# A change to a kernel

A Trainium2 kernel in raw Bass. Each change is traced through the code before it is run; then its result is given, and at the end why.

## The inputs

From the reference program:

~~~python
D_MODEL = 1024
BATCH = 1
SEQ = 128
DEPTH = 1
DEC_BATCH = 1
DEC_SEQ = 1024
PAST_LEN = 128
GRID_W = 64
MLA_HEADS = 4
MLA_NOPE = 128
MLA_ROPE = 64
MLA_QK = MLA_NOPE + MLA_ROPE
MLA_V = 128
Q_RANK = 512
KV_RANK = 256
ROPE_AXIS = MLA_ROPE // 2
ROPE_BASE = 10000.0
Q_BLOCK = 128
RET_HEADS = 4
RET_DK = 128
RET_DV = 128
RET_CHUNK = 128
IN_SIZES = (Q_RANK, KV_RANK, MLA_ROPE, RET_HEADS * RET_DK, RET_HEADS * RET_DK, RET_HEADS * RET_DV, RET_HEADS * RET_DV)
IN_DIM = Q_RANK + KV_RANK + MLA_ROPE + 2 * RET_HEADS * RET_DK + 2 * RET_HEADS * RET_DV
MIX_DIM = MLA_HEADS * MLA_V + RET_HEADS * RET_DV
PEER_HEADS = 8
PEER_QDIM = 256
PEER_HALF = PEER_QDIM // 2
N_KEYS = 128
N_EXPERTS = N_KEYS * N_KEYS
PEER_TOPK = 16
PEER_BLOCK = 128
EPS = 1e-6
kernel_name = "hybrid_mla_retention_peer_diffusion_step"
~~~

The reference program's inputs, by name, type and shape:

~~~text
x_prompt: float32 [1, 128, 1024]
x_sample: float32 [1, 1024, 1024]
c: float32 [1, 1024]
cache_ckv: float32 [1, 1, 128, 256]
cache_krope: float32 [1, 1, 128, 64]
state_ret: float32 [1, 1, 2, 4, 128, 128]
c_ctx: float32 [1024]
w_ada: float32 [1, 1024, 6144]
b_ada: float32 [1, 6144]
norm1_w: float32 [1, 1024]
w_in: float32 [1, 1024, 2880]
q_norm_w: float32 [1, 512]
w_uq: float32 [1, 512, 768]
kv_norm_w: float32 [1, 256]
w_ukv: float32 [1, 256, 1024]
q_head_norm_w: float32 [1, 192]
k_head_norm_w: float32 [1, 192]
ret_decay_logit: float32 [1, 2, 4]
ret_gn_w: float32 [1, 512]
w_out: float32 [1, 1024, 1024]
norm2_w: float32 [1, 1024]
w_pq: float32 [1, 1024, 2048]
sub_keys1: float32 [1, 128, 128]
sub_keys2: float32 [1, 128, 128]
u_table: float32 [1, 16384, 1024]
v_table: float32 [1, 16384, 1024]
~~~

## The kernel

This version passes the check below. Parts that the changes do not touch are left out, as marked.

~~~python
import itertools
import numpy as np
import concourse.bass as bass
from concourse import mybir
from contextlib import ExitStack
F32 = mybir.dt.float32
F32R = mybir.dt.float32r
U16 = mybir.dt.uint16
U32 = mybir.dt.uint32
BF16 = mybir.dt.bfloat16
F16 = mybir.dt.float16
ALU = mybir.AluOpType
ACT = mybir.ActivationFunctionType
AX = mybir.AxisListType
P = 128
D = 1024
KD = D // P
TILES = 9
CTX = TILES
T = TILES * P
HEADS = 4
NOPE, ROPE, QK = 128, 64, 192
Q_RANK, KV_RANK = 512, 256
Z_ATT = Q_RANK + KV_RANK + ROPE
Z_RET = 4 * HEADS * P
IN_DIM = Z_ATT + Z_RET
CHUNK = 320
CUT = 3 * CHUNK - Z_ATT
# ... lines 29 to 64 left out
def rope_constants():
    nf = ROPE // 4
    freqs = np.power(np.float32(10000.0), -np.arange(nf, dtype=np.float32) / np.float32(nf)).astype(np.float32)
    t = np.arange(8 * P)
    out = np.zeros((TILES + 1, P, 2, ROPE), np.float32)
    out[:, :, 0] = 1.0
    for axis, pos in enumerate((t // GRID_W, t % GRID_W)):
        ang = pos.astype(np.float32)[:, None] * freqs
        cos, sin = np.cos(ang).astype(np.float32), np.sin(ang).astype(np.float32)
        at = axis * 2 * nf
# ... lines 75 to 79 left out
        self.eng, self.sem, self.base, self.n = eng, sem, 0, 0
# ... lines 81 to 105 left out
    def sb(self, name, shape, dt=F32):
        return self.stack.enter_context(self.nc.sbuf_tensor(name, shape, dt))
    def ps(self, name, shape, dt=F32):
        return self.stack.enter_context(self.nc.psum_tensor(name, shape, dt))
def stage_modulation(nc, sem, m, keep, a):
# ... lines 111 to 137 left out
        sem(x) for x in ("sig_done", "cond_full", "sc_ready", "ada_hi_full", "ada_lo_full", "unit_done", "rows_done", "post_done"))
    gate_full, gate_kept, mod_done = sem("gate_full"), sem("gate_kept"), sem("mod_done")
    dve_a, act_a, lg_ready, ln_in, ln_out, rel_done = (
        sem(x) for x in ("dve_a", "act_a", "lg_ready", "ln_in", "ln_out", "rel_done"))
    ss, rms, rec, xn_full, turned, modulated_full, hi_full, lo_full = (
        sem(x) for x in ("first_ss", "first_rms", "first_rec", "first_xn", "first_turned", "first_mod", "first_hi", "first_lo"))
# ... lines 144 to 148 left out
    at = lambda c: ORDER[c // 2] * D + c % 2 * 512
    with nc.Block() as block:
        @block.sync
        def _(sp):
            def load(u):
                wait_count(sp, ada_lo_full, u - DEPTH + 1)
                c, half = u // 2, u % 2
                sp.dma_start(wada[u % DEPTH][:], wv[:, half * KU:(half + 1) * KU, at(c):at(c) + 512]).then_inc(raw_in[u % DEPTH], 16)
# ... lines 157 to 178 left out
        def _(pool):
            for q in range(4):
                part, raw = slice(q * KP, (q + 1) * KP), keep.w_raw[q % 2]
# ... lines 182 to 187 left out
        def _(pe):
            def unit(u):
                c, half, s = u // 2, u % 2, u % 2
                pe.wait_ge(ada_lo_full, u + 1)
                if half == 0:
                    wait_count(pe, rows_done, c - 1)
                for k in range(KU):
                    kk = half * KU + k
# ... lines 196 to 303 left out
        def _(act):
# ... lines 305 to 308 left out
            nc.scalar.activation(dk[:, 0, :], dk[:, 0, :], ACT.Exp, scale=-1.0).then_inc(ln_in, 1)
            act.wait_ge(ln_out, 1)
            nc.scalar.activation(dk[:, 4, :], dk[:, 1, :], ACT.Ln).then_inc(act_a, 1)
            def upper(u):
                act.wait_ge(raw_in[u % DEPTH], u // DEPTH * 16 + 16)
                wait_count(act, unit_done, u - 1)
                nc.scalar.activation(wa_hi[u % 2][:], wada[u % DEPTH][:], ACT.Copy).then_inc(ada_hi_full, 1)
            def squares(t):
                act.wait_ge(x_in[t], 16)
                nc.scalar.activation(hT[:].rearrange("p k c -> p (k c)"), xt[t], ACT.Square, accum_out=st[t][:, 0:1]).then_inc(ss, 1)
                act.wait_ge(ss, t + 1)
                nc.scalar.activation(st[t][:, 1:2], st[t][:, 0:1], ACT.Sqrt, scale=1.0 / D, bias=keep.cols[:, 4:5]).then_inc(rms, 1)
            def modulated(t):
# ... lines 322 to 325 left out
                for k in range(KD):
                    last = nc.scalar.activation(hT[:, k, :], pT[:, k, :], ACT.Identity, scale=keep.mod[:, 0, c, k:k + 1],
                                                bias=keep.mod[:, 1, c, k:k + 1])
                last.then_inc(modulated_full, 1)
            def gates(c):
                part, half = c // 2 - 4, slice(c % 2 * 512, c % 2 * 512 + 512)
                act.wait_ge(gate_full, c - 7)
                act.wait_ge(xn_full, 2)
                nc.scalar.activation(gate_rows[:, part, half], pgate[0:2, c % 2, :], ACT.Copy).then_inc(gate_kept, 1)
# ... lines 335 to 337 left out
            for u in range(UNITS):
                upper(u)
                if u == 1:
                    act.wait_ge(lg_ready, 1)
                    act.wait_ge(const_in, 80)
                    for n, (dirn, col) in enumerate(((0, 0), (1, 1), (0, 2), (1, 3))):
                        nc.scalar.activation(keep.dec[:, n, :], keep.log_decay[:, dirn * 4:dirn * 4 + 4], ACT.Exp, scale=keep.cols[:, col:col + 1])
                    nc.scalar.activation(keep.cdec[:], keep.log_decay[:], ACT.Exp, scale=keep.cols[:, 5:6]).then_inc(rel_done, 1)
# ... lines 346 to 358 left out
def stage_project(nc, sem, m, keep, a):
# ... lines 360 to 381 left out
        sem(x) for x in ("ss_done", "rms_done", "rstd_done", "xn_full", "T_full", "mod_full", "proj_hi_full", "h_full"))
    whi_full, w_full, z_full, z_read, ctx_in, waited = (
        sem(x) for x in ("whi_full", "w_full", "z_full", "z_read", "ctx_in", "split_waited"))
# ... lines 385 to 396 left out
    with nc.Block() as block:
        @block.sync
        def _(sp):
# ... lines 400 to 406 left out
            sp.dma_start(keep.z1[:, CTX, Q_RANK:Q_RANK + KV_RANK], a["cache_ckv"]).then_inc(ctx_in, 16)
            sp.dma_start(keep.z1[:, CTX, Q_RANK + KV_RANK:Z_ATT], a["cache_krope"]).then_inc(ctx_in, 16)
# ... lines 409 to 432 left out
        def _(pool):
            def split(c, s):
# ... lines 435 to 439 left out
                for q in range(PARTS):
                    part, raw = slice(q * KP, (q + 1) * KP), keep.w_raw[q % 2]
# ... lines 442 to 448 left out
        def _(act):
            act.sem_inc(z_read, 3)
            def squares(t):
                s = t % 2
                act.wait_ge(x_in[s], t // 2 * 16)
                nc.scalar.activation(h_hi[t][:].rearrange("p k c -> p (k c)"), xt[s][:], ACT.Square, accum_out=st[s][:, 0:1]).then_inc(ss_done, 1)
                act.wait_ge(ss_done, t + 1)
                nc.scalar.activation(st[s][:, 1:2], st[s][:, 0:1], ACT.Sqrt, scale=1.0 / D, bias=keep.cols[:, 4:5]).then_inc(rms_done, 1)
            def modulated(t):
# ... lines 458 to 462 left out
                for k in range(KD):
                    last = nc.scalar.activation(hT[:, k, :], pT[t % 2][:, k, :], ACT.Identity, scale=keep.mod[:, 0, c, k:k + 1],
                                                bias=keep.mod[:, 1, c, k:k + 1])
                last.then_inc(mod_full, 1)
            def evict(c, t):
                act.wait_ge(z_full, (c + 1) * TILES + t + 1)
                bank = pz[t % 3]
                if isinstance(c, int) and c < 2:
                    nc.scalar.activation(keep.z1[:, t, c * CHUNK:(c + 1) * CHUNK], bank[:, 0:CHUNK], ACT.Copy).then_inc(z_read, 1)
                    return
                if isinstance(c, int):
                    nc.scalar.activation(keep.z1[:, t, 2 * CHUNK:Z_ATT], bank[:, 0:CHUNK - CUT], ACT.Copy)
                    wait_count(act, z_out[t % 3], t // 3 * 16)
                    nc.scalar.activation(zs[t % 3][:, 0:CUT], bank[:, CHUNK - CUT:CHUNK], ACT.Copy).then_inc(z_read, 1)
# ... lines 477 to 480 left out
                nc.scalar.activation(zs[t % 3][:], bank[:, 0:CHUNK], ACT.Copy).then_inc(z_read, 1)
                act.wait_ge(z_read, c * TILES + t + 4)
                act.dma_start(keep.z_dram[t][:, bass.ds(c * CHUNK - Z_ATT, CHUNK)], zs[t % 3][:]).then_inc(z_out[t % 3], 16)
# ... lines 484 to 536 left out
        def _(pe):
# ... lines 538 to 545 left out
            def multiply(c, s, t):
                pe.wait_ge(z_read, c * TILES + t + 1)
                for k in range(KD):
                    for n, (h, w) in enumerate(((h_hi, w_hi), (h_hi, w_lo), (h_lo, w_hi))):
# ... lines 550 to 556 left out
                        if FIRST <= t + 1 < TILES:
                            transposed(t + 1)
                        pe.wait_ge(h_full, t + 1)
                    multiply(c, s, t)
            chunks(pe, chunk)
def stage_qkv(nc, named, m, keep, a):
    sem = lambda x: named("qkv_" + x)
    w_hi, w_lo = m.sb("uq_hi", [P, 4, HEADS * QK], F32R), m.sb("uq_lo", [P, 4, HEADS * QK], F32R)
    w_ukv = m.sb("w_ukv", [P, 2, HEADS * 2 * P])
    w_raw, qncol, kvn, wqh, wkh = keep.w_uq, keep.qncol, keep.kvn, keep.wqh, keep.wkh
    rope = m.sb("rope", [P, TILES + 1, 2, ROPE])
# ... lines 568 to 584 stand in the diff
    q_rest = keep.mix[:].rearrange("p t c -> p (t c)")[:, ALL * (Z_ATT + ROPE):ALL * (Z_ATT + ROPE) + HEADS * ROPE].bitcast(F32R)
    pcq = m.ps("pcq", [P, 4, P])
    pckv = m.ps("pckv", [P, 512])
    pq = m.ps("pq", [P, 2, 512])
    pkv = m.ps("pkv", [P, 2, 512])
    pf = [m.ps(f"pf{i}", [P, 4, P]) for i in range(2)]
    rope_in, ukv_in = sem("rope_in"), sem("ukv_in")
    uq_hi_full, uq_lo_full = sem("uq_hi_full"), sem("uq_lo_full")
    z_squares, z_rms, z_rec, ckvn_full, zT_full = (sem(x) for x in ("z_squares", "z_rms", "z_rec", "ckvn_full", "zT_full"))
    cq_hi_full, cq_lo_full, ckvT_full, q_full, kv_full = (sem(x) for x in ("cq_hi_full", "cq_lo_full", "ckvT_full", "q_full", "kv_full"))
    qs_full, ks_full, v_kept, q_squares, k_squares, q_sum, k_sum, head_sum, head_rms, head_rec = (
        sem(x) for x in ("qs_full", "ks_full", "v_kept", "q_squares", "k_squares", "q_sum", "k_sum", "head_sum", "head_rms", "head_rec"))
    k_ready, qn_done, q_turned, q_ready, kT_full, qT_full, rest_full = (
        sem(x) for x in ("k_ready", "qn_done", "q_turned", "q_ready", "kT_full", "qT_full", "rest_full"))
# ... lines 599 to 605 stand in the diff
        def _(sp):
            sp.dma_start(rope[:], a["rope"]).then_inc(rope_in, 16)
            sp.dma_start(w_ukv[:], a["w_ukv"].rearrange("(k p) n -> p k n", p=P)).then_inc(ukv_in, 16)
# ... lines 609 to 614 stand in the diff
                sp.dma_start(keep.q_dram[t], keep.q_halves[t % 2][:].bitcast(F32)).then_inc(q_out[t % 2], 16)
            sp.wait_ge(cache_out, 32)
            for i in range(2):
                sp.wait_ge(q_out[i], 16 * len(range(i, TILES - 2, 2)))
        @block.gpsimd
        def _(pool):
            def key_rows(t):
                pool.wait_ge(kr_ready, t + 1)
                four = kr.rearrange("p (a b c) -> p a b c", a=2, b=2)
                for b in range(2):
                    last = nc.gpsimd.tensor_copy(k_rows[:, :, b, b * ROPE:(b + 1) * ROPE], four[:, :, b])
                last.then_inc(k_split, 1)
                pool.wait_ge(k_split, t + 1)
                for b in range(2):
                    last = nc.gpsimd.tensor_sub(k_rows[:, :, b, (1 - b) * ROPE:(2 - b) * ROPE], four[:, :, b],
                                                k_rows[:, :, b, b * ROPE:(b + 1) * ROPE].bitcast(F32))
                last.then_inc(k_rows_full, 1)
            def query_rows(t):
                if t >= CTX:
                    return
                pool.wait_ge(q_ready, t + 1)
                wait_count(pool, rest_full, t)
# ... lines 637 to 642 stand in the diff
        @block.scalar
        def _(act):
            def statistics(t):
                if t > CTX:
                    return
                z, s = keep.z1[:, t], st[t % 4]
                if t >= 4:
# ... lines 650 to 657 stand in the diff
            def latent_hi(t):
                if t >= CTX:
                    return
                act.wait_ge(zT_full, t + 1)
                if t >= 2:
                    act.wait_ge(q_full, t - 1)
                for k in range(4):
                    last = nc.scalar.activation(cqT_hi[t % 2][:, k, :], pcq[:, k, :], ACT.Identity, scale=qncol[:, k:k + 1])
                last.then_inc(cq_hi_full, 1)
            def queries(t):
                if t >= CTX:
# ... lines 669 to 673 left out
                nc.scalar.activation(qs[t % 2][:].rearrange("p (b h) c -> p b (h c)", b=2), pq[:, :, 0:2 * QK], ACT.Copy, scale=st[t % 4][:, 5:6]).then_inc(qs_full, 1)
                act.wait_ge(qs_full, t + 1)
                wait_count(act, q_sum, t)
                nc.scalar.activation(q_sq, qs[t % 2][:].rearrange("p h c -> p (h c)"), ACT.Square, scale=QK ** -0.5).then_inc(q_squares, 1)
            def keys(t):
                act.wait_ge(ks_full, t + 1)
                wait_count(act, k_sum, t)
                nc.scalar.activation(k_sq, ks[:].rearrange("p h c -> p (h c)"), ACT.Square, scale=QK ** -0.5).then_inc(k_squares, 1)
                nc.scalar.activation(keep.v[t].rearrange("p (b h v) -> p b h v", b=2, h=2),
                                     pkv[:].rearrange("p b (h c) -> p b h c", h=2)[:, :, :, P:2 * P], ACT.Copy).then_inc(v_kept, 1)
                act.wait_ge(head_sum, t + 1)
                lo = 4 if t == CTX else 0
                nc.scalar.activation(hst[t % 2][:, 1, lo:8], hst[t % 2][:, 0, lo:8], ACT.Sqrt, bias=keep.cols[:, 4:5]).then_inc(head_rms, 1)
            def key_columns(t):
                cols = slice(t * P, (t + 1) * P)
                act.wait_ge(kT_full, t + 1)
                nc.scalar.activation(keep.kn_hi[:, :, cols], pf[0][:], ACT.Copy).then_inc(kn_hi_kept, 1)
                nc.scalar.activation(keep.k_rope[:, :, cols], pf[1][:], ACT.Copy).then_inc(k_rope_kept, 1)
            def query_columns(t):
                if t >= CTX:
                    return
                act.wait_ge(qT_full, t + 1)
                wait_count(act, q_out[t % 2], t // 2 * 16)
                nc.scalar.activation(keep.q_halves[t % 2][:, 0:4], pf[0][:], ACT.Copy).then_inc(qn_hi_kept, 1)
                nc.scalar.activation(keep.q_halves[t % 2][:, 8:12], pf[1][:], ACT.Copy).then_inc(q_rope_kept, 1)
            def query_rest(t):
# ... lines 700 to 706 stand in the diff
            act.wait_ge(keep.uq_in, 16)
            for c in range(2):
                nc.scalar.activation(w_hi[:, 2 * c:2 * c + 2], w_raw[:, 2 * c:2 * c + 2], ACT.Copy).then_inc(uq_hi_full, 1)
            latent_hi(0)
            statistics(2)
            for t in range(-1, ALL):
                if t >= 0:
                    keys(t)
                    query_rest(t - 1)
                queries(t + 1)
# ... lines 717 to 723 left out
        def _(dve):
            def latent_norm(t):
                if t >= CTX:
# ... lines 727 to 729 left out
                nc.vector.reciprocal(s[:, 5:7], s[:, 3:5]).then_inc(z_rec, 1)
                dve.wait_ge(z_rec, t + 1)
                wait_count(dve, zT_full, t)
                if t == 1:
                    dve.wait_ge(cache_out, 32)
                nc.vector.scalar_tensor_tensor(out=ckvn, in0=keep.z1[:, t, Q_RANK:Q_RANK + KV_RANK], scalar=s[:, 6:7],
                                               in1=kvn[:], op0=ALU.mult, op1=ALU.mult).then_inc(ckvn_full, 1)
            def latent_lo(t):
                if t > CTX:
                    return
# ... lines 740 to 746 stand in the diff
                for k in range(4):
                    last = nc.vector.scalar_tensor_tensor(out=cqT_lo[t % 2][:, k, :], in0=pcq[:, k, :], scalar=qncol[:, k:k + 1],
                                                          in1=cqT_hi[t % 2][:, k, :].bitcast(F32), op0=ALU.mult, op1=ALU.subtract)
                last.then_inc(cq_lo_full, 1)
            def rotate(x, cos, sin, m1, m2, done):
                nc.vector.tensor_mul(m1, x, cos)
                x4 = [v.rearrange("p h (a b f) -> p h a b f", a=2, b=2) for v in (x, sin, m2)]
                for b in range(2):
                    last = nc.vector.tensor_mul(x4[2][:, :, :, b], x4[0][:, :, :, 1 - b], x4[1][:, :, :, b])
                last.then_inc(done, 1)
            def query_sum(t):
                if t >= CTX:
# ... lines 759 to 761 left out
                nc.vector.tensor_reduce(hst[t % 2][:, 0, 0:4], by_head(q_sq), AX.X, ALU.add).then_inc(q_sum, 1)
            def query_low(t):
# ... lines 764 to 766 left out
                half = keep.q_halves[t % 2]
                nc.vector.tensor_sub(half[:, 4:8], pf[0][:], half[:, 0:4].bitcast(F32)).then_inc(qn_lo_kept, 1)
            def heads(t):
# ... lines 770 to 772 left out
                nc.vector.tensor_copy(ks[:].rearrange("p (b h) c -> p b h c", b=2),
                                      pkv[:].rearrange("p b (h c) -> p b h c", h=2)[:, :, :, 0:NOPE]).then_inc(ks_full, 1)
# ... lines 775 to 777 left out
                nc.vector.tensor_reduce(h[:, 0, 4:8], by_head(k_sq), AX.X, ALU.add).then_inc(k_sum, 1)
# ... lines 779 to 781 left out
                lo = 4 if t == CTX else 0
# ... lines 783 to 785 left out
                nc.vector.tensor_mul(by_head(kr), km[:, t].unsqueeze(1).to_broadcast([P, HEADS, ROPE]),
                                     h[:, 2, 4:8].unsqueeze(2).to_broadcast([P, HEADS, ROPE])).then_inc(kr_ready, 1)
                for n in range(HEADS):
                    last = nc.vector.scalar_tensor_tensor(out=ks[:, n, :], in0=ks[:, n, :], scalar=h[:, 2, 4 + n:5 + n], in1=wkh[:, 0:NOPE],
                                                          op0=ALU.mult, op1=ALU.mult)
                last.then_inc(k_ready, 1)
                if t != CTX:
# ... lines 793 to 798 left out
                    rotate(qs[t % 2][:, :, NOPE:QK], rope[:, t, 0:1].to_broadcast([P, HEADS, ROPE]), rope[:, t, 1:2].to_broadcast([P, HEADS, ROPE]),
                           by_head(m1), by_head(m2), q_turned)
                    dve.wait_ge(q_turned, t + 1)
                    nc.vector.tensor_add(qr, m1, m2).then_inc(q_ready, 1)
                dve.wait_ge(kn_hi_kept, t + 1)
                cols = slice(t * P, (t + 1) * P)
                nc.vector.tensor_sub(keep.kn_lo[:, :, cols], pf[0][:], keep.kn_hi[:, :, cols].bitcast(F32)).then_inc(kn_lo_kept, 1)
# ... lines 806 to 817 left out
            nc.vector.tensor_mul(weighted, keep.z1[:, :, Q_RANK + KV_RANK:Z_ATT], wkh[:, NOPE:QK].unsqueeze(1).to_broadcast([P, ALL, ROPE])).then_inc(km_done, 1)
# ... lines 819 to 825 left out
            for t in range(ALL):
                heads(t)
        @block.tensor
        def _(pe):
            def latent_turned(t):
                if t > CTX:
                    return
                wait_count(pe, ckvT_full, t)
                wait_count(pe, cq_lo_full, min(t, CTX))
                src = keep.z1[:, CTX, Q_RANK:Q_RANK + KV_RANK]
                if t != CTX:
                    src = ckvn
# ... lines 838 to 840 left out
                for k in range(2):
                    last = nc.tensor.transpose(pckv[:, k * P:(k + 1) * P], src[:, k * P:(k + 1) * P], keep.ident)
                last.then_inc(zT_full, 1)
            def query(t):
                if t >= CTX:
# ... lines 846 to 848 left out
                for b in range(2):
                    cols = slice(b * 2 * QK, (b + 1) * 2 * QK)
                    for k in range(4):
                        for n, (x, w) in enumerate(((cqT_hi, w_hi), (cqT_hi, w_lo), (cqT_lo, w_hi))):
                            last = nc.tensor.matmul(pq[:, b, 0:2 * QK], x[t % 2][:, k, :], w[:, k, cols], start=k == n == 0, stop=k == 3 and n == 2)
                last.then_inc(q_full, 1)
            def key_value(t):
                if t > CTX:
                    return
                pe.wait_ge(ckvT_full, t + 1)
                wait_count(pe, v_kept, t)
                for b in range(2):
                    for k in range(2):
                        last = nc.tensor.matmul(pkv[:, b, :], ckvT[t % 2][:, k, :], w_ukv[:, k, b * 512:(b + 1) * 512], start=k == 0, stop=k == 1)
                last.then_inc(kv_full, 1)
            def turned_keys(t):
                pe.wait_ge(k_ready, t + 1)
                wait_count(pe, qn_lo_kept, min(t, CTX))
                for h in range(HEADS):
                    nc.tensor.transpose(pf[0][:, h, :], ks[:, h, :], keep.ident)
                pe.wait_ge(k_rows_full, t + 1)
                wait_count(pe, rest_kept, min(t, CTX))
                for h in range(HEADS):
                    last = nc.tensor.transpose(pf[1][:, h, :], k_rows[:, h // 2, h % 2, :].bitcast(F32), keep.ident)
                last.then_inc(kT_full, 1)
            def turned_queries(t):
                if t >= CTX:
# ... lines 876 to 878 left out
                for h in range(HEADS):
                    nc.tensor.transpose(pf[0][:, h, :], qs[t % 2][:, h, 0:NOPE], keep.ident)
                pe.wait_ge(q_rows_full, t + 1)
                pe.wait_ge(k_rope_kept, t + 1)
                for h in range(HEADS):
                    last = nc.tensor.transpose(pf[1][:, h, :], q_rows[:, h].rearrange("p a c -> p (a c)").bitcast(F32), keep.ident)
                last.then_inc(qT_full, 1)
            def turned_rest(t):
# ... lines 887 to 889 left out
                for b in range(2):
                    last = nc.tensor.transpose(pf[1][:, b, :], q_rest[:, b * P:(b + 1) * P].bitcast(F32), keep.ident)
# ... lines 892 to 898 left out
            for t in range(ALL):
# ... lines 900 to 905 left out
def stage_attention(nc, sem, m, keep, a):
# ... lines 907 to 916 left out
    SCALE = QK ** -0.5
# ... lines 918 to 926 left out
        sem(x) for x in ("mid_full", "low_full", "last_full", "mid_kept", "low_kept", "last_kept"))
    o_full, rec_done, o_read = (sem(x) for x in ("o_full", "rec_done", "o_read"))
    q_in = [sem(f"q_in{i}") for i in range(2)]
    last_of = {t: n for n, (t, h) in enumerate(order)}
# ... lines 931 to 935 left out
    with nc.Block() as block:
# ... lines 937 to 949 left out
                if p + RING < len(pieces):
                    load(p + RING)
            for x in range(RING):
                sp.wait_ge(row_out[x], 16 * len(range(x, len(pieces), RING)))
        @block.tensor
        def _(pe):
            def scores(n, cuts):
                if n >= N:
                    return
                t, h = order[n]
# ... lines 960 to 966 stand in the diff
                    width = CUT3 if whole(n) else P
                    out, at = ps_s[n % 2][:, b, 0:width], first_key(n) * P + b * CUT3
                    keys = slice(at, at + width)
                    nc.tensor.matmul(out, q[:, h], keep.kn_hi[:, h, keys], start=True, stop=False)
# ... lines 971 to 977 stand in the diff
                for k in range(lo, hi):
                    last = nc.tensor.transpose(out[:, k - lo, :], probs[n % 2][:, k * P:(k + 1) * P], keep.ident)
                return last
            def values(n):
                t, h = order[n]
                pe.wait_ge(low_kept, n + 1)
                if whole(n):
                    pe.wait_ge(mid_kept, late(n))
                    pe.wait_ge(last_kept, late(n))
                for k in range(blocks(n)):
# ... lines 988 to 1006 left out
        def _(act):
            def exps(n):
# ... lines 1009 to 1016 left out
                nc.scalar.activation(out, spread(ps_s[n % 2], n), ACT.Exp, scale=SCALE, bias=s[:, 1:2], accum_out=s[:, 2:3]).then_inc(p_full, 1)
                if t > 1 and n == last_of[t]:
                    act.dma_start(keep.q_halves[t % 2][:].bitcast(F32), keep.q_dram[t - 2]).then_inc(q_in[t % 2], 16)
            def keep_turned(n):
                wait_count(act, o_full, n)
                if whole(n):
                    act.wait_ge(mid_full, late(n))
                    nc.scalar.activation(pT_sb[:, 4:8, :], ps_mid[:], ACT.Copy).then_inc(mid_kept, 1)
                act.wait_ge(low_full, n + 1)
                low = min(4, blocks(n))
                nc.scalar.activation(pT_sb[:, 0:low, :], ps_low[:, 0:low, :], ACT.Copy).then_inc(low_kept, 1)
                if whole(n):
                    act.wait_ge(last_full, late(n))
                    nc.scalar.activation(pT_sb[:, 8, :], ps_last, ACT.Copy).then_inc(last_kept, 1)
# ... lines 1031 to 1072 left out
def stage_retention(nc, sem, m, keep, a):
# ... lines 1074 to 1097 left out
    on = m.sb("on", [P, HEADS, P])
# ... lines 1099 to 1105 left out
        sem(x) for x in ("qf_full", "qb_full", "kf_full", "ret_qT", "ret_kT", "ret_qfT", "ret_qbT"))
    t1_full, t2_full, a_full, aT_full, o_full, st_full, sf_next, sig_full, sg_full = (
        sem(x) for x in ("ret_t1", "ret_t2", "ret_a", "ret_aT", "ret_o", "ret_st", "sf_next", "gate_sig", "gate_silu"))
    decays_full, waited = sem("decays_full"), sem("aggr_waited")
    stats_full, var_full, std_full, rec_full, on_full, mix_done, fin_full, st_out, mask_full = (
        sem(x) for x in ("ret_stats", "ret_var", "ret_std", "ret_rec", "ret_on", "ret_mix", "fin_full", "st_out", "ret_mask"))
# ... lines 1112 to 1121 left out
    with nc.Block() as block:
# ... lines 1123 to 1187 left out
        def _(pe):
# ... lines 1189 to 1224 left out
            def result(t):
# ... lines 1226 to 1233 left out
                for h in range(HEADS):
                    v = slice(h * P, (h + 1) * P)
# ... lines 1236 to 1261 left out
        def _(act):
            act.wait_ge(keep.ret_in, 64)
            for n in range(8):
                last = nc.scalar.activation(decays[:, n, :], chunk[:, C_RELF + n // 4, :], ACT.Exp, scale=keep.log_decay[:, n:n + 1])
            last.then_inc(decays_full, 1)
            def copies(t):
# ... lines 1268 to 1271 left out
                nc.scalar.activation(qT[:], bank_q[:], ACT.Copy).then_inc(qT_full, 1)
                nc.scalar.activation(kT[:], bank_k[:], ACT.Copy).then_inc(kT_full, 1)
                act.wait_ge(t2_full, t + 1)
                wait_count(act, o_full, t - 1)
                nc.scalar.activation(qfT[t % 2][:], bank_qf[:], ACT.Copy).then_inc(qfT_full, 1)
# ... lines 1277 to 1293 left out
        def _(dve):
            dve.wait_ge(keep.ret_in, 64)
            def chain(n):
# ... lines 1297 to 1299 left out
                for h in range(HEADS):
                    v = slice(h * P, (h + 1) * P)
# ... lines 1302 to 1334 left out
            def state(t):
# ... lines 1336 to 1344 left out
                for h in range(HEADS):
                    v = slice(h * P, (h + 1) * P)
# ... lines 1347 to 1382 left out
def stage_scores(nc, sem, m, keep, a):
# ... lines 1384 to 1422 left out
        sem(x) for x in ("mx_full", "mt_full", "mT_full", "po_full", "xt2_in", "x1_full", "x1_out", "ss2", "rms2", "rec2", "xn2_full"))
    ht_full, hs_full, h2_out, psc_full, sc_full, dve_t, e_in, e_out, pairs_full, pt_full, pairs_read, gated, idxf_full, step_full, hot_full, picked = (
        sem(x) for x in ("ht_full", "hs_full", "h2_out", "psc_full", "sc_full", "topk_dve", "e_in", "e_out",
                         "pairs_full", "pairsT_full", "pairs_read", "gated", "idxf_full", "step_full", "hot_full", "picked"))
# ... lines 1427 to 1430 left out
    with nc.Block() as block:
# ... lines 1432 to 1470 left out
        def _(pool):
            pool.sem_inc(picked, 2)
            def all_marks():
                for s, row in enumerate((keep.cols[:, 6:6 + TOPK], keep.grid[:, C_IOTA, 0:TOPK])):
# ... lines 1475 to 1483 left out
            def pick(t):
# ... lines 1485 to 1491 left out
                for s, index in enumerate((step1[:], i4[:, :, 1, :])[0:1 if shared else 2]):
# ... lines 1493 to 1507 left out
        def _(pe):
# ... lines 1509 to 1520 left out
            def project(t):
                pe.wait_ge(mT_full, t + 1)
                wait_count(pe, gated, t)
                for half in range(2):
                    for k in range(KD):
                        last = nc.tensor.matmul(po[:, half, :], mT[:, k, :], w_out[:, k, half * 512:(half + 1) * 512], start=k == 0, stop=k == KD - 1)
# ... lines 1527 to 1546 left out
            def before():
# ... lines 1548 to 1553 left out
                for g in range(G):
                    pe.wait_ge(wp_in[g % PLACES], 16 * (g // PLACES + 1))
                    for half in range(2):
                        bank = psc[:, 4 * (n % 4):4 * (n % 4) + 4, :]
                        wait_count(pe, wc_read_a if n % 2 == 0 else wc_read_d, n // 2 - 1)
                        for k in range(4):
                            at = (half * 4 + k) * P
# ... lines 1561 to 1581 left out
        def _(act):
            def mix_columns(t):
                act.wait_ge(mt_full, t + 1)
                wait_count(act, po_full, t)
                nc.scalar.activation(mT[:], pT[:], ACT.Copy).then_inc(mT_full, 1)
            def squares(t):
                act.wait_ge(x1_full, t + 1)
                nc.scalar.activation(xn[:], x1[:], ACT.Square, accum_out=st[:, 0:1]).then_inc(ss, 1)
                act.wait_ge(ss, t + 1)
                nc.scalar.activation(st[:, 1:2], st[:, 0:1], ACT.Sqrt, scale=1.0 / D, bias=keep.cols[:, 4:5]).then_inc(rms, 1)
            def scaled(t):
                act.wait_ge(rec, t + 1)
                nc.scalar.activation(xn[:], x1[:], ACT.Copy, scale=st[:, 2:3]).then_inc(xn_full, 1)
            def modulated(t):
# ... lines 1596 to 1599 left out
                for k in range(KD):
                    last = nc.scalar.activation(hs[:, k, :], pT[:, k, :], ACT.Identity, scale=keep.mod[:, 2, c, k:k + 1], bias=keep.mod[:, 3, c, k:k + 1])
                last.then_inc(hs_full, 1)
            def keep_scores(t):
                act.wait_ge(psc_full, t + 1)
                wait_count(act, e_in, t + 1)
                nc.scalar.activation(sc[:], psc[:], ACT.Copy).then_inc(sc_full, 1)
# ... lines 1607 to 1610 left out
            def keep_pairs(t):
                act.wait_ge(pt_full, t + 2)
                nc.scalar.activation(keep.pairsT[:, :, bass.ds(t * P, P)], pT[:, 0:3, :], ACT.Copy).then_inc(pairs_read, 1)
            def before():
# ... lines 1615 to 1618 left out
                for n in range(0, 2 * G, 2):
                    act.wait_ge(wc_full, n + 1)
                    nc.scalar.activation(wc[:, (n % 2) * 4:(n % 2) * 4 + 4, n // 2, :], psc[:, 4 * (n % 4):4 * (n % 4) + 4, :], ACT.Copy).then_inc(wc_read_a, 1)
# ... lines 1622 to 1641 left out
        def _(dve):
# ... lines 1643 to 1667 left out
            def weights(t):
# ... lines 1669 to 1674 left out
                for s, op in enumerate((ALU.is_ge, ALU.is_equal)):
                    nc.vector.tensor_tensor(hot[:, s], selabf[:, s].unsqueeze(1).to_broadcast([P, TOPK, PAIRS]), marks[:, s], op).then_inc(hot_full, 1)
            def finish(t):
# ... lines 1678 to 1684 left out
                for half in (8, 4, 2):
                    link(nc.vector.tensor_add(hot[:, :, 0:half], hot[:, :, 0:half], hot[:, :, half:2 * half]))
# ... lines 1687 to 1737 left out
class WeightSteps:
# ... lines 1739 to 1745 left out
        self.nc, self.keep = nc, keep
# ... lines 1747 to 1753 left out
    def keys(self, dve):
# ... lines 1755 to 1757 left out
    def vector(self, dve, n, s):
        nc, keep = self.nc, self.keep
        shape = [P, self.SETS, N_KEYS, self.IN]
        column = lambda x: x[:, bass.ds(n * self.B, self.B)].rearrange("p (c b) -> p c b", b=self.IN).unsqueeze(2).to_broadcast(shape)
        keys = self.iota.unsqueeze(1).to_broadcast(shape)
        dve.wait_ge(self.pw_full, n + 1)
        nc.vector.tensor_tensor(self.hot_j[s][:], keys, column(keep.index[:, 1]), ALU.is_equal).then_inc(self.equal_full, 1)
        nc.vector.tensor_tensor(self.hot_i[s][:], keys, column(keep.index[:, 0]), ALU.is_equal)
# ... lines 1766 to 1777 left out
    def scalar(self, act, n, s, banks):
# ... lines 1779 to 1781 left out
        self.nc.scalar.activation(out.rearrange("p j b -> p b j"), banks[s % len(banks)], ACT.Copy, scale=1.0 / SHARE_UNIT).then_inc(self.pw_read, 1)
# ... lines 1783 to 1787 left out
def stage_experts(nc, sem, m, keep, a):
# ... lines 1789 to 1793 left out
    two = lambda name, shape, dt=F32: [m.sb(f"{name}{i}", shape, dt) for i in range(2)]
# ... lines 1795 to 1826 left out
        sem(x) for x in ("rows_used", "rows_gelu", "sums_done", "xs_in", "sparse_mul", "sparse_full", "sparse_out"))
    x1_in, y_out = [sem(f"x1_in{i}") for i in range(GROUP)], [[sem(f"y_out{g}{i}") for i in range(GROUP)] for g in range(GROUPS)]
    h_hi_full, h_lo_full, uhi_full, ulo_full, vhi_full, vlo_full, a_full, gelu_full, g_full, ghi_full, glo_full, y_step, y_tile, y_mul, y_full = (
        sem(x) for x in ("h_hi_full", "h_lo_full", "uhi_full", "ulo_full", "vhi_full", "vlo_full", "a_full", "gelu_full",
                         "g_full", "ghi_full", "glo_full", "y_step", "y_tile", "y_mul", "y_full"))
# ... lines 1832 to 1842 left out
        both = lambda n, j, s: (pre(n, j, s), late(n, j, s) if late else None)
# ... lines 1844 to 1875 left out
    with nc.Block() as block:
# ... lines 1877 to 1908 left out
        def _(act):
            act.sem_inc(w.wt_free, 1)
            act.sem_inc(w.pw_read, w.LEAD)
            for s in range(SPARSE):
                act.wait_ge(cols_turned, s + 1)
                nc.scalar.activation(keep.h_rows[:, s, :], p_h, ACT.Copy).then_inc(cols_read, 1)
            def split(n, j, s):
                act.wait_ge(u_in[s], used(n, s) * 16 + 16)
                wait_count(act, a_full, n - 1)
                nc.scalar.activation(u_hi[s][:], u_raw[s][:], ACT.Copy).then_inc(uhi_full, 1)
            def split_v(n, j, s):
                act.wait_ge(v_in[s], used(n, s) * 16 + 16)
                wait_count(act, y_step, n)
                nc.scalar.activation(v_hi[s][:], v_raw[s][:], ACT.Copy).then_inc(vhi_full, 1)
# ... lines 1923 to 1926 left out
            for g in range(GROUPS):
                def first():
                    if g == 0:
                        act.wait_ge(h_in, 16)
                        nc.scalar.activation(h_hi[:], h_lo[:].bitcast(F32), ACT.Copy).then_inc(h_hi_full, 1)
# ... lines 1932 to 1986 left out
        def _(dve):
# ... lines 1988 to 1998 left out
            w.keys(dve)
# ... lines 2000 to 2025 left out
            def dots(j):
                for s in range(SPARSE):
                    slot = rows[s][j % SLOTS]
                    dve.wait_ge(rows_in[s][j % SLOTS], 16 * (j // SLOTS + 1))
                    nc.vector.tensor_tensor_reduce(out=slot[:], in0=slot[:], in1=keep.h_rows[:, s, :], op0=ALU.mult, op1=ALU.add,
                                                   scale=1.0, scalar=0.0, accum_out=keep.dots[:, s, j:j + 1]).then_inc(rows_used, 1)
# ... lines 2032 to 2088 left out
        def _(pe):
# ... lines 2090 to 2105 left out
            for g in range(GROUPS):
# ... lines 2107 to 2116 left out
                def up(n, j, s):
# ... lines 2118 to 2122 left out
                    def product(i, part, vv, begin, stop):
                        for half in range(2):
                            last = nc.tensor.matmul(p_y[i][:, half, :], part[s][:, i * P:(i + 1) * P], vv[s][:, half * 512:(half + 1) * 512],
# ... lines 2126 to 2148 left out
def build(nc, a, debug=None):
    with ExitStack() as stack:
        top = Mem(nc, stack)
        keep = Keep()
        def run(stage):
            taken = []
            def sem(name):
                taken.append(nc.alloc_semaphore(name=name))
                return taken[-1]
# ... lines 2158 to 2161 left out
        keep.grid = top.sb("grid", [P, 2, P])
        keep.ident = keep.grid[:, C_IDENT, :]
        keep.cols = top.sb("cols", [P, 6 + TOPK])
        keep.mod = top.sb("mod", [P, 4, 2, KD])
        keep.dec = top.sb("dec", [P, 4, HEADS])
        keep.cdec = top.sb("cdec", [P, 8])
        keep.log_decay = top.sb("log_decay", [P, 8])
        keep.pairsT = top.sb("pairsT", [P, 3, T])
        keep.experts, keep.dots, keep.shares = (keep.pairsT[:, r, 0:DENSE_AT].rearrange("p (s k) -> p s k", s=SPARSE) for r in range(3))
        keep.z_dram = nc.dram_tensor("z_spill", [TILES, P, Z_RET], F32).ap()
        keep.x1_dram = nc.dram_tensor("x1_spill", [TILES, P, D], F32).ap()
        keep.h2_dram = nc.dram_tensor("h2_spill", [P, KD, T], F32).ap()
        keep.w_dram = nc.dram_tensor("weights_spill", [DENSE // BLOCK, P, N_KEYS, BLOCK], F32).ap()
# ... lines 2175 to 2181 stand in the diff
        early = keep.pairsT[:].rearrange("p r t -> p (r t)")
        keep.kv_early = [early[:, n * 2 * HEADS * P:(n + 1) * 2 * HEADS * P].rearrange("p (a c) -> p a c", a=2) for n in range(2)]
        keep.chunk_early = early[:, 4 * HEADS * P:4 * HEADS * P + 4 * P].rearrange("p (n c) -> p n c", n=4)
        keep.state_early = early[:, 5 * HEADS * P:6 * HEADS * P]
        keep.ret_in = stack.enter_context(nc.semaphore("ret_in"))
        with ExitStack() as s1:
            m1 = Mem(nc, s1)
            keep.mix = m1.sb("mix", [P, TILES, D])
            s4 = stack.enter_context(ExitStack())
            m4 = Mem(nc, s4)
            late_v = m4.sb("late_v", [P, 6, HEADS * P])
            keep.w_uq = late_v[:].rearrange("p t c -> p (t c)").rearrange("p (k n) -> p k n", k=4)
            keep.qncol, keep.kvn = m4.sb("qncol", [P, 4]), m4.sb("kvn", [P, KV_RANK])
            keep.wqh, keep.wkh = m4.sb("wqh", [P, QK]), m4.sb("wkh", [P, QK])
            keep.z1 = keep.mix[:].rearrange("p t c -> p (t c)")[:, 0:(TILES + 1) * Z_ATT].rearrange("p (t c) -> p t c", c=Z_ATT)
            with ExitStack() as s2:
                m2 = Mem(nc, s2)
                keep.w_hi, keep.w_lo = ([m2.sb(f"w_{x}{i}", [P, KD, CHUNK], F32R) for i in range(2)] for x in ("hi", "lo"))
                keep.h_first = [[m2.sb(f"h_{x}{t}", [P, KD, P], F32R) for t in range(2)] for x in ("hi", "lo")]
                keep.w_raw = [m2.sb(f"w_raw{i}", [P, KD // 4, CHUNK]) for i in range(2)]
                run(stage_modulation)
                run(stage_project)
            if debug and debug(nc, stack, keep, "z1"):
# ... lines 2205 to 2211 stand in the diff
                run(stage_qkv)
                if debug and debug(nc, stack, keep, "qkv"):
                    return
                run(stage_attention)
            s4.close()
            keep.w_out = m1.sb("w_out", [P, KD, D])
            keep.gate_mix = m1.sb("gate_mix", [P, 2, D])
            run(stage_retention)
            if debug and debug(nc, stack, keep, "mix"):
                return
            run(stage_scores)
            if debug and debug(nc, stack, keep, "topk"):
                return
        keep.h_rows = top.sb("h_rows", [P, SPARSE, D])
        keep.index, keep.parts = (top.sb(x, [P, 2, DENSE], F16)[:] for x in ("index", "parts"))
# ... lines 2227 to 2250 left out
def kernel(**inputs):
# ... lines 2252 to 2255 left out
    a = {k: nc.dram_tensor(f"in_{k}", v.shape, F32, kind="ExternalInput").ap() for k, v in arrays.items()}
    a["out"] = [nc.dram_tensor(f"out_{i}", s, F32, kind="ExternalOutput").ap() for i, s in enumerate(_OUTS)]
# ... lines 2258 to 2260 left out
~~~

## The check

Each version is built for the chip and then run in the instruction-level simulator with its race detector on. The run must end, and the outputs must be finite and agree with the reference within bounds. A version can fail by a data race, a semaphore race, a deadlock, NaN or inf, wrong values, a read of memory that it has not written, or a refusal by the build. The simulator fills memory that was never written with NaN and refuses most reads of bytes that still belong to an earlier tile.

## Change 1, to the kernel above

~~~diff
--- before.py
+++ after.py
@@ -568,17 +568,18 @@
     st = [m.sb(f"qst{i}", [P, 8]) for i in range(4)]
     hst = [m.sb(f"hst{i}", [P, 3, 8]) for i in range(2)]
     cqT_hi, cqT_lo = ([m.sb(f"cqT_{x}{i}", [P, 4, P], F32R) for i in range(2)] for x in ("hi", "lo"))
-    ckvT = [m.sb(f"ckvT{i}", [P, 2, P]) for i in range(2)]
     qs = [m.sb(f"qs{i}", [P, HEADS, QK]) for i in range(2)]
     ks = m.sb("ks", [P, HEADS, NOPE])
     k_rows, q_rows = m.sb("k_rows", [P, 2, 2, 2 * ROPE], F32R), m.sb("q_rows", [P, HEADS, 2, ROPE], F32R)
     scratch = keep.pairsT[:].rearrange("p r t -> p (r t)")
-    sizes = {"q_sq": HEADS * QK, "k_sq": HEADS * NOPE, "z_sq": Z_ATT, "m1": HEADS * ROPE, "m2": HEADS * ROPE,
+    sizes = {"q_sq": HEADS * QK, "k_sq": HEADS * NOPE, "z_sq": Q_RANK + ROPE, "ckvT": KV_RANK, "m1": HEADS * ROPE, "m2": HEADS * ROPE,
              "qr": HEADS * ROPE, "kr": HEADS * ROPE, "ckvn": KV_RANK}
     starts = dict(zip(sizes, itertools.accumulate(sizes.values(), initial=0)))
-    q_sq, k_sq, z_junk, m1, m2, qr, kr, ckvn = (scratch[:, starts[x]:starts[x] + sizes[x]] for x in sizes)
+    q_sq, k_sq, z_junk, first_ckvT, m1, m2, qr, kr, ckvn = (scratch[:, starts[x]:starts[x] + sizes[x]] for x in sizes)
+    ckvT = [first_ckvT.rearrange("p (a k) -> p a k", a=2), m.sb("ckvT1", [P, 2, P])[:]]
     by_head = lambda x: x.rearrange("p (h c) -> p h c", h=HEADS)
     ALL = TILES + 1
+    kv_junk = keep.kn_hi[:, 0:2, CTX * P:ALL * P]
     km = keep.mix[:].rearrange("p t c -> p (t c)")[:, ALL * Z_ATT:ALL * (Z_ATT + ROPE)].rearrange("p (t c) -> p t c", c=ROPE)
     km_temps = [keep.early_v[:].rearrange("p t c -> p (t c)")[:, i * ALL * ROPE:(i + 1) * ALL * ROPE].rearrange("p (t c) -> p t c", c=ROPE)
                 for i in range(3)]
@@ -599,7 +600,7 @@
     kr_ready, k_split, k_rows_full, q_split, q_rows_full = (sem(x) for x in ("kr_ready", "k_split", "k_rows_full", "q_split", "q_rows_full"))
     kn_hi_kept, kn_lo_kept, k_rope_kept, qn_hi_kept, qn_lo_kept, q_rope_kept, rest_kept = (
         sem(x) for x in ("kn_hi_kept", "kn_lo_kept", "k_rope_kept", "qn_hi_kept", "qn_lo_kept", "q_rope_kept", "rest_kept"))
-    q_out = [sem(f"q_out{i}") for i in range(2)]
+    q_out, zeros_full = [sem(f"q_out{i}") for i in range(2)], sem("zeros_full")
     km_done, cache_out = sem("km_done"), sem("cache_out")
     with nc.Block() as block:
         @block.sync
@@ -609,6 +610,7 @@
             sp.dma_start(a["out"][3][0, 0], keep.z1[:, 0, Q_RANK + KV_RANK:Z_ATT]).then_inc(cache_out, 16)
             sp.wait_ge(ckvn_full, 1)
             sp.dma_start(a["out"][2][0, 0], ckvn).then_inc(cache_out, 16)
+            sp.wait_ge(zeros_full, 1)
             for t in range(TILES - 2):
                 for kept in (qn_hi_kept, qn_lo_kept, q_rope_kept, rest_kept):
                     sp.wait_ge(kept, t + 1)
@@ -637,6 +639,11 @@
                 nc.gpsimd.tensor_copy(q_rows[:], by_head(qr).unsqueeze(2).to_broadcast([P, HEADS, 2, ROPE])).then_inc(q_split, 1)
                 pool.wait_ge(q_split, t + 1)
                 nc.gpsimd.tensor_sub(by_head(q_rest), by_head(qr), q_rows[:, :, 0].bitcast(F32)).then_inc(q_rows_full, 1)
+            for half in keep.q_halves:
+                for b, other in enumerate((slice(ROPE, 2 * ROPE), slice(0, ROPE))):
+                    last = nc.gpsimd.memset(half[other, 12 + b:16:2].bitcast(F32), 0.0)
+            last.then_inc(zeros_full, 1)
+            pool.wait_ge(zeros_full, 1)
             for t in range(ALL):
                 key_rows(t)
                 query_rows(t)
@@ -650,8 +657,8 @@
                     act.wait_ge(head_sum, t - 3)
                 if t != CTX:
                     nc.scalar.activation(z_junk[:, 0:Q_RANK], z[:, 0:Q_RANK], ACT.Square, scale=Q_RANK ** -0.5, accum_out=s[:, 0:1])
-                    nc.scalar.activation(z_junk[:, Q_RANK:Q_RANK + KV_RANK], z[:, Q_RANK:Q_RANK + KV_RANK], ACT.Square, scale=KV_RANK ** -0.5, accum_out=s[:, 1:2])
-                nc.scalar.activation(z_junk[:, Q_RANK + KV_RANK:Z_ATT], z[:, Q_RANK + KV_RANK:Z_ATT], ACT.Square, scale=QK ** -0.5, accum_out=s[:, 2:3]).then_inc(z_squares, 1)
+                    nc.scalar.activation(kv_junk, z[:, Q_RANK:Q_RANK + KV_RANK].rearrange("p (a k) -> p a k", a=2), ACT.Square, scale=KV_RANK ** -0.5, accum_out=s[:, 1:2])
+                nc.scalar.activation(z_junk[:, Q_RANK:Q_RANK + ROPE], z[:, Q_RANK + KV_RANK:Z_ATT], ACT.Square, scale=QK ** -0.5, accum_out=s[:, 2:3]).then_inc(z_squares, 1)
                 act.wait_ge(z_squares, t + 1)
                 if t != CTX:
                     nc.scalar.activation(s[:, 3:5], s[:, 0:2], ACT.Sqrt, bias=keep.cols[:, 4:5]).then_inc(z_rms, 1)
@@ -700,7 +707,9 @@
                 if t < 0:
                     return
                 act.wait_ge(rest_full, t + 1)
-                nc.scalar.activation(keep.q_halves[t % 2][:, 12:14], pf[1][:, 0:2], ACT.Copy).then_inc(rest_kept, 1)
+                for b, own in enumerate((slice(0, ROPE), slice(ROPE, 2 * ROPE))):
+                    last = nc.scalar.activation(keep.q_halves[t % 2][own, 12 + b:16:2], pf[1][own, 0:2], ACT.Copy)
+                last.then_inc(rest_kept, 1)
             statistics(0)
             statistics(1)
             act.wait_ge(keep.norms_in, 64)
@@ -740,7 +749,7 @@
                 dve.wait_ge(zT_full, t + 1)
                 if t >= 2:
                     dve.wait_ge(kv_full, t - 1)
-                nc.vector.tensor_copy(ckvT[t % 2][:], pckv[:, 0:KV_RANK].rearrange("p (k t) -> p k t", k=2)).then_inc(ckvT_full, 1)
+                nc.vector.tensor_copy(ckvT[t % 2], pckv[:, 0:KV_RANK].rearrange("p (k t) -> p k t", k=2)).then_inc(ckvT_full, 1)
                 if t == CTX:
                     return
                 dve.wait_ge(cq_hi_full, t + 1)
@@ -960,7 +969,7 @@
                 wait_count(pe, p_full, n - 1)
                 if t < TILES - 2:
                     pe.wait_ge(q_in[t % 2], (TILES - 1 - t) // 2 * 16 if t else 16 * (TILES // 2))
-                q, own = keep.q_halves[t % 2], slice((h % 2) * ROPE, (h % 2 + 1) * ROPE)
+                q = keep.q_halves[t % 2]
                 for b in cuts:
                     if b and not whole(n):
                         continue
@@ -971,7 +980,7 @@
                     nc.tensor.matmul(out, q[:, h], keep.kn_lo[:, h, keys], start=False, stop=False)
                     nc.tensor.matmul(out, q[:, 4 + h], keep.kn_hi[:, h, keys], start=False, stop=False)
                     nc.tensor.matmul(out, q[:, 8 + h], keep.k_rope[:, h, keys], start=False, stop=False)
-                    last = nc.tensor.matmul(out, q[own, 12 + h // 2], keep.k_rope[own, h, keys], start=False, stop=True)
+                    last = nc.tensor.matmul(out, q[:, 12 + h], keep.k_rope[:, h, keys], start=False, stop=True)
                     if b == 2 or not whole(n):
                         last.then_inc(s_full, 1)
             def turn(out, n, lo, hi):
@@ -2175,7 +2184,7 @@
         keep.u_rows = nc.dram_tensor("u_rows", [N_EXPERTS, D], F32).ap()
         keep.w_in_in = [stack.enter_context(nc.semaphore(f"w_in_in{c}")) for c in range(2)]
         keep.gate_dram = nc.dram_tensor("gate_rows", [2, 2, D], F32).ap()
-        keep.q_dram = nc.dram_tensor("q_halves", [TILES - 2, P, 14, P], F32).ap()
+        keep.q_dram = nc.dram_tensor("q_halves", [TILES - 2, P, 16, P], F32).ap()
         keep.gate_out = stack.enter_context(nc.semaphore("gate_out"))
         keep.uq_in, keep.norms_in = stack.enter_context(nc.semaphore("uq_in")), stack.enter_context(nc.semaphore("norms_in"))
         keep.w_out_in = stack.enter_context(nc.semaphore("w_out_in"))
@@ -2205,7 +2214,7 @@
                 return
             with ExitStack() as s2:
                 m2 = Mem(nc, s2)
-                keep.q_halves = [m2.sb(f"q_halves{i}", [P, 14, P], F32R) for i in range(2)]
+                keep.q_halves = [m2.sb(f"q_halves{i}", [P, 16, P], F32R) for i in range(2)]
                 keep.kn_hi, keep.kn_lo, keep.k_rope = (m2.sb(x, [P, HEADS, T + P], F32R) for x in ("kn_hi", "kn_lo", "k_rope"))
                 keep.early_v = m2.sb("early_v", [P, 4, HEADS * P])
                 keep.v = [keep.early_v[:, t] for t in range(4)] + [late_v[:, t] for t in range(6)]
~~~

### Trace

1. The hunks in order.
 - Scratch: `sizes` gives `z_sq` Q_RANK + ROPE floats and adds `ckvT`. `ckvT[0]` becomes a view of `pairsT`, `ckvT[1]` stays allocated, and `kv_junk` names a corner of `keep.kn_hi`.
 - Semaphore: `zeros_full` is created beside `q_out`.
 - SP: one wait on `zeros_full` before the spill loop.
 - Pool: four memsets on slots 12 to 15 of `q_halves`, an increment and a wait.
 - ACT `statistics`: two junk outputs move.
 - ACT `query_rest`: one copy becomes two half-partition copies.
 - DVE `latent_lo`: the `[:]` goes.
 - Attention `scores`: the fifth matmul uses all 128 partitions and slot 12+h.
 - `q_dram` and `q_halves` go from 14 to 16 slots.

2. Scratch bounds. `pairsT` holds 3*1152 = 3456 floats. The sizes are 768, 512, 576, 256, 256, 256, 256, 256, 256, in total 3392. The old list gave 768+512+832+5*256 = 3392 too. `z_junk` is 1280..1855, `ckvT[0]` is 1856..2111, and `m1` still starts at 2112. The unpack has nine names for nine keys, in the same order.

3. Does any write still reach `ckvT[0]` through `z_junk`? The writes are `z_junk[:, 0:Q_RANK]` (1280..1791) and `z_junk[:, Q_RANK:Q_RANK + ROPE]` (1792..1855). Nothing crosses 1856. The old middle write now goes to `kv_junk`.

4. `ckvT` lifetime. DVE writes `ckvT[t % 2]` after `zT_full` t+1 and, for t >= 2, `kv_full` t-1. For t=2 it needs `kv_full` 1, so the matmuls of t=0 on slot 0 have completed. For t=8 it needs 7, so t=6 is done. CTX=9 uses slot 1. PE reads under `pe.wait_ge(ckvT_full, t + 1)`. Both entries are access patterns of [P,2,128], so `[:, k, :]` works on both. `kv_early`, `chunk_early` and `state_early` share `pairsT`; their loads are not printed, but in this stage they would also fall on q_sq, k_sq and m2, which this version keeps where they were.

5. `kv_junk`. `kn_hi` is [P,4,1280]; columns CTX*P:ALL*P are 1152..1279, inside it. The output [P,2,128] matches the rearranged 256-column input. Could a real key be overwritten? `statistics(t)` writes it only for t != CTX, so last at t=8, and then `act.wait_ge(z_squares, t + 1)` holds ACT until that group is done. The real contents come from `key_columns(9)` on the same ACT queue, after `kT_full` 10. ScalarE is strict FIFO, and its `statistics(8)` must precede the queries and keys of tile 8. Other tiles' `kn_lo` subtractions read only their own columns, so nobody reads the junk. The F32R output with an fp32 `accum_out` has the form of `squares` in the projection, which squares into `h_hi`. Is the sum right? accum_out adds along the free dims, 256 values, as before.

6. Memset geometry. b=0: partitions 64..127, slots 12 and 14. b=1: partitions 0..63, slots 13 and 15. This happens in both buffers. `query_rest`: b=0 writes partitions 0..63 of slots 12, 14; b=1 writes 64..127 of 13, 15. Every byte of the four slots is covered exactly once, with shape [64,2,128] on both sides. Start partitions 0 and 64 are legal, and the source in PSUM is read on the same partitions.

7. Which heads arrive where? The transpose of `q_rest[:, b*128:(b+1)*128]` puts head 2b on partitions 0..63 and head 2b+1 on 64..127 of `pf[1][:, b]`. Slots 12 and 14 receive heads 0 and 2, slots 13 and 15 receive heads 1 and 3. That is 12+h for each head.

8. Does the full-K product add something unwanted? `k_rows` holds the high part of a parity-b head at b*ROPE and its low remainder in the other half. The old matmul took own half times own half. Now the other half multiplies zeros by `k_rope`, which is finite there since `q[:, 8 + h]` already multiplies all its partitions. The sum is unchanged.

9. Ordering of the zeros. SP's first spill (t=0) follows `zeros_full` 1 and all four kept semaphores. Pool runs four memsets, and only the last increments. Its cores each run instructions in order and completion needs all eight, idle ones included, so the last completion covers the earlier three. Pool itself waits before `key_rows`, so `k_split` and everything behind it follow. ACT's writes to these slots need `rest_full`, behind `q_rows_full` from the same Pool stream. Neither of the two waits can hang: the memsets wait on nothing.

10. Do zeros survive? Tiles 0..6 are spilled with 16 slots, zeros included; tile 8 stays in buffer 0 and tile 7 in buffer 1. In `exps`, the reload writes the whole buffer from `q_dram[t - 2]`, shapes [P,16,P] both sides. `q_in` counts are untouched.

11. `rest_kept` still rises once per tile, on the second copy. The first copy precedes it in ACT's FIFO, so PE's next write of `pf[1]` behind `rest_kept` is covered.

12. Would the build refuse F32R operands whose zeros were written as F32? The reload already fills these buffers through `.bitcast(F32)` from DRAM, and zero is exact. A rule specific to memset producers is not stated by the Trainium skill.

13. Space in `stage_qkv`, bytes per partition.
 - Top: 1024+88+256+64+32+32+13824 = 15320.
 - mix 36864, late_v 12288, and qncol, kvn, wqh, wkh 2576: 67048.
 - q_halves 2*8192: 83432. Three key arrays 61440: 144872. early_v 8192: 153064.
 - uq 24576, w_ukv 8192, rope 5120, statistics 320: 191272.
 - cqT 8192, ckvT1 1024, qs 6144, ks 2048, k_rows and q_rows 4096: 212776.
 The skill's SBUF page gives 224 KiB less 16 KiB scratch, about 208 KiB. Only a few dozen bytes remain; rounding cols and qncol up to 32 would take 24. It fits, narrowly; lines 2158 to 2161 are left out. Without moving `ckvT[0]` it would be 213800, over the limit.

14. `stage_attention` carries 2048 more bytes on a base of 153064, leaving about 59,800. Its allocations are left out, so no total can be formed.

15. Weighing. No ordering, shape or arithmetic fault is found. The riskiest new access is the full-partition read of slots 12 to 15; the `zeros_full` waits and the whole-buffer spill close it. What remains is the narrow space margin and a possible producer rule for F32R. The forecast is that it passes.

Verdict before the run: it passes the check (chance of passing: 82 in 100).

### Result

The version passed the check. It also gave the right result on a Trainium2 chip.

## Why change 1 passed

A near version failed with a data race:

~~~text
RaceCondition: Serialization hazard (Pool instruction with Q7 core 0 writing SBUF partitions 64-79 then Pool instruction with Q7 core 4 writing SBUF partitions 64-79): the earlier instruction is Pool instruction #80 and engine Pool is only synchronized with Pool instructions through #77 when the current instruction issues; two Q7 cores both reading, or both writing, the same 16 SBUF partitions at the same time can corrupt data and hang the Pool engine (seen on trn2 hardware). Make the Pool engine wait for the earlier instruction's completion before it issues the current one.
Earlier instruction:
[cut]
~~~

From that version to this one:

~~~diff
--- before.py
+++ after.py
@@ -644,4 +644,5 @@
                     last = nc.gpsimd.memset(half[other, 12 + b:16:2].bitcast(F32), 0.0)
             last.then_inc(zeros_full, 1)
+            pool.wait_ge(zeros_full, 1)
             for t in range(ALL):
                 key_rows(t)
~~~

The easiest place to break is Pool's own order. `half[other, 12 + b:16:2]` with b=0 starts at partition 64, so Q7 cores 0 to 3 write partitions 64 to 127. The first `tensor_copy` of `key_rows` covers 128 partitions from 0, so core 4 writes partitions 64-79.

The near version lacked `pool.wait_ge(zeros_full, 1)` after the memsets. The message reports core 0, then core 4, writing 64-79. The earlier instruction is likely the second buffer's b=0 memset and the later one that `tensor_copy`. Two memsets cannot be the pair, since those starting at 0 stop at partition 63. `kr_ready` comes from DVE and does not show that the memsets are complete.

The skill's GPSIMD page agrees that consecutive Pool instructions are no barrier. Here only the last memset increments. A core runs its shares in order, and completion needs all eight cores, so `zeros_full` at 1 covers the earlier memsets too. SP's separate wait keeps the first spill behind the zeros.

The trace in hindsight. The forecast was right. Step 9 decided it: "Pool itself waits before `key_rows`", with completion over all eight cores covering the earlier memsets. It never counted cores from the start partition, so it did not name the hazard that this wait closes; step 15 credited the waits only with protecting the zeros. The pass settles step 12's doubt about zeros written through `.bitcast(F32)` and the narrow margin of step 13, which rested partly on left-out lines. It also settles the room in `stage_attention` that step 14 could not total.

To carry over. When Pool instructions with different start partitions are added, count the Q7 cores from each start and check for a completion wait or an explicit drain before the next Pool instruction in which other cores read, or write, the same 16 partitions as the earlier one did, both reading or both writing.
